# A change to a kernel

A Trainium2 kernel in Tile for eight cores. Each change is traced through the code before it is run; then its result is given, and at the end why.

## The inputs

From the reference program:

~~~python
D_MODEL = 1024
BATCH = 1
SEQ = 1024
DEPTH = 1
SSM_D_INNER = D_MODEL
SSM_HEAD_DIM = 64
SSM_HEADS = SSM_D_INNER // SSM_HEAD_DIM
SSM_GROUPS = 4
SSM_STATE = 128
SSM_CONV = 4
SSM_CHUNK = 128
SSM_CONV_DIM = SSM_D_INNER + 2 * SSM_GROUPS * SSM_STATE
ATT_D = D_MODEL
ATT_HEAD_DIM = 64
ATT_HEADS = ATT_D // ATT_HEAD_DIM
ATT_BLOCK = 128
RMS_EPS = 1e-6
IN_SPLITS = (SSM_D_INNER, SSM_CONV_DIM, SSM_HEADS, ATT_D, ATT_D, ATT_D, ATT_HEADS, ATT_D, D_MODEL, D_MODEL)
IN_COLS = SSM_D_INNER + SSM_CONV_DIM + SSM_HEADS + 4 * ATT_D + ATT_HEADS + 2 * D_MODEL
kernel_name = 'hybrid_ssd_fox_gated_merge'
_drawn_inputs = setup_float32
def setup_float32(seed: int = 0) -> dict:
    key = jax.random.key(0)
    ks = jax.random.split(key, 16)
    f32 = jnp.float32
    nl = DEPTH
    nrm = jax.random.normal
    x = nrm(ks[0], (BATCH, SEQ, D_MODEL), f32)
    pre_norm_g = 1.0 + 0.05 * nrm(ks[1], (nl, D_MODEL), f32)
    w_in = nrm(ks[2], (nl, D_MODEL, IN_COLS), f32) * D_MODEL ** -0.5
    conv_w = nrm(ks[3], (nl, SSM_CONV, SSM_CONV_DIM), f32) * SSM_CONV ** -0.5
    conv_b = 0.02 * nrm(ks[4], (nl, SSM_CONV_DIM), f32)
    dt0 = jnp.exp(jax.random.uniform(ks[5], (nl, SSM_HEADS), f32, minval=math.log(1e-3), maxval=math.log(1e-1)))
    dt_bias = dt0 + jnp.log(-jnp.expm1(-dt0))
    a_log = jnp.log(jax.random.uniform(ks[6], (nl, SSM_HEADS), f32, minval=1.0, maxval=16.0))
    d_skip = 1.0 + 0.1 * nrm(ks[7], (nl, SSM_HEADS), f32)
    ssm_norm_g = 1.0 + 0.05 * nrm(ks[8], (nl, SSM_D_INNER), f32)
    fgate_b = jax.random.uniform(ks[9], (nl, ATT_HEADS), f32, minval=1.0, maxval=4.0)
    w_branch_ssm = nrm(ks[10], (nl, SSM_D_INNER, D_MODEL), f32) * SSM_D_INNER ** -0.5
    w_branch_att = nrm(ks[11], (nl, ATT_D, D_MODEL), f32) * ATT_D ** -0.5
    w_out = nrm(ks[12], (nl, D_MODEL, D_MODEL), f32) * D_MODEL ** -0.5
    post_norm_g = 1.0 + 0.05 * nrm(ks[13], (nl, D_MODEL), f32)
    return {'x': x, 'pre_norm_g': pre_norm_g, 'w_in': w_in, 'conv_w': conv_w, 'conv_b': conv_b,
            'dt_bias': dt_bias, 'a_log': a_log, 'd_skip': d_skip, 'ssm_norm_g': ssm_norm_g,
            'fgate_b': fgate_b, 'w_branch_ssm': w_branch_ssm, 'w_branch_att': w_branch_att,
            'w_out': w_out, 'post_norm_g': post_norm_g}
def setup_float32(seed=0):
    import zlib
    import numpy as np
    out = dict(_drawn_inputs(seed))
    spreads = {}
    factors = {'conv_b': 2.977}
    for name, (base, spread) in spreads.items():
        noise = np.random.default_rng([zlib.crc32(name.encode()), seed]).standard_normal(out[name].shape)
        drawn = base * np.exp(spread * noise) if base else spread * noise
        out[name] = __import__('jax').numpy.asarray(drawn.astype(out[name].dtype))
    for name, factor in factors.items():
        out[name] = (out[name] * factor).astype(out[name].dtype)
    return out
def setup_inputs():
    return {k: jnp.asarray(v).astype(jnp.bfloat16) for k, v in setup_float32(0).items()}
~~~

## The kernel

This version passes the check below.

~~~python
from contextlib import ExitStack
import concourse.bass as bass
import concourse.tile as tile
from concourse import mybir
from concourse.libnrt import PhysicalAddress
from concourse.replica_groups import get_dma_mask_from_physical, logical_to_physical_core_id
F32 = mybir.dt.float32
BF = mybir.dt.bfloat16
ACT = mybir.ActivationFunctionType
ALU = mybir.AluOpType
AX = mybir.AxisListType
T = 1024
KT = 8
EPS = 1e-6
O_Z, O_XS, O_B, O_C, O_DT = 0, 1024, 2048, 2560, 3072
O_Q, O_K, O_V, O_F, O_ZA, O_GS, O_GA = 3088, 4112, 5136, 6160, 6176, 7200, 8224
def input_shard_spec():
    c8 = ("core_a", "core_b", "hbm")
    return {
        "dt_bias": (None, c8),
        "a_log": (None, c8),
        "d_skip": (None, c8),
        "fgate_b": (None, c8),
    }
class Ordered:
    def __init__(self, tc, engine):
        self._tc, self._engine = tc, engine
    def __getattr__(self, name):
        call = getattr(self._engine, name)
        def issue(*args, **kwargs):
            return self._tc.keep_in_program_order(call(*args, **kwargs))
        return issue
def kernel(tc: tile.TileContext, ins: dict, outs: list) -> None:
    nc = tc.nc
    pe, dve, act, pool, sp = (Ordered(tc, e) for e in (nc.tensor, nc.vector, nc.scalar, nc.gpsimd, nc.sync))
    win, out, x2 = ins["w_in"][0], outs[0], ins["x"][0]
    pid = nc.partition_id()
    grp = pid // 2
    bc = (pid % 2) * 512 + grp * 128
    groups = [list(range(8))]
    with (
        tc.sbuf_pool(name="sb", bufs=1) as sb,
        tc.psum_pool(name="ps", bufs=1) as ps,
        ExitStack() as exchanges,
    ):
        _n = [0]
        def S(shape, dt=BF, tag=None, bufs=1):
            _n[0] += 1
            return sb.tile(shape, dt, name=f"t{_n[0]}", tag=tag or f"t{_n[0]}", bufs=bufs)
        def P(tag, shape, dt):
            _n[0] += 1
            return ps.tile(list(shape), dt, name=f"p{_n[0]}", tag=tag, bufs=2)
        def P1(shape=(128, 512), dt=F32):
            return P("b1", shape, dt)
        def PM(shape=(128, 512), dt=F32):
            return P("mm", shape, dt)
        def P2(shape=(128, 1024), dt=F32):
            return P("b2", shape, dt)
        def load_cols(off, n, idx, width=None, tag=None):
            t = S([128, KT, width or n], tag=tag)
            sp.dma_start(out=t[:, :, 0:n], in_=win[:, bass.ds(idx * n + off, n)].rearrange("(k p) c -> p k c", p=128))
            return t
        xb = [S([128, 1024], BF, tag=f"pk{b}", bufs=2) for b in range(8)]
        rows_g = S([8, 128])
        rows = S([18, 128])
        act.dma_start(out=rows_g[:], in_=ins["pre_norm_g"][0].rearrange("(k p) -> k p", p=128))
        for b in range(8):
            sp.dma_start(out=xb[b][:], in_=x2[b * 128:(b + 1) * 128, :])
        wv = S([128, KT, 132])
        hp = S([128, 6])
        for i, off in enumerate((O_DT, O_F)):
            sp.dma_start(out=wv[:, :, 128 + 2 * i:130 + 2 * i], in_=win[:, bass.ds(pid * 2 + off, 2)].rearrange("(k p) c -> p k c", p=128))
        sp.dma_start(out=wv[:, :, 0:128], in_=win[:, bass.ds(pid * 128 + O_V, 128)].rearrange("(k p) c -> p k c", p=128))
        w_q = load_cols(O_Q, 128, pid, tag="w_q")
        for i, nm_ in enumerate(("dt_bias", "fgate_b", "a_log")):
            sp.dma_start(out=hp[:, 2 * i:2 * i + 2], in_=ins[nm_][0:1, :].to_broadcast([128, 2]))
        sp.dma_start(out=rows[0:8, :], in_=ins["ssm_norm_g"][0].rearrange("(k p) -> k p", p=128))
        for i, cols in enumerate((bass.ds(pid * 128, 128), bass.ds(bc + 1024, 128))):
            sp.dma_start(out=rows[8 + 4 * i:12 + 4 * i, :], in_=ins["conv_w"][0][:, cols])
            sp.dma_start(out=rows[16 + i:17 + i, :], in_=ins["conv_b"][0:1, cols])
        w_k = load_cols(O_K, 128, pid, tag="w_k")
        dsk16 = S([128, 1])
        for h in range(2):
            sp.dma_start(out=dsk16[h * 64:(h + 1) * 64, :], in_=ins["d_skip"][0:1, h:h + 1].to_broadcast([64, 1]))
        w_bc = S([128, KT, 128], tag="w_B")
        sp.dma_start(out=w_bc[:], in_=win[:, bass.ds(bc + O_B, 128)].rearrange("(k p) c -> p k c", p=128))
        w_xs = load_cols(O_XS, 128, pid, tag="w_xs")
        w_z = load_cols(O_Z, 128, pid, tag="w_z")
        w_za = load_cols(O_ZA, 128, pid, tag="w_za")
        w_g = S([128, KT, 2048], tag="w_g")
        for k in range(0, KT, 2):
            sp.dma_start(out=w_g[:, k:k + 2, :], in_=win[k * 128:(k + 2) * 128, O_GS:O_GS + 2048].rearrange("(k p) c -> p k c", p=128))
        w_bs = S([128, KT, 1024], tag="w_bs")
        w_ba = S([128, KT, 1024])
        for t, nm_ in ((w_bs, "w_branch_ssm"), (w_ba, "w_branch_att")):
            for k in range(0, KT, 4):
                sp.dma_start(out=t[:, k:k + 4, :], in_=ins[nm_][0][k * 128:(k + 4) * 128, :].rearrange("(k p) c -> p k c", p=128))
        x_own = [[S([128, 256]) for _ in range(2)] for _ in range(2)]
        pg_b = S([128, 256])
        for j in range(4):
            js = slice(j * 32, (j + 1) * 32)
            for c in range(2):
                for i in range(2):
                    sp.dma_start(out=x_own[c][i][js, :], in_=x2[bass.ds(pid * 64 + c * 512 + i * 32, 32), j * 256:(j + 1) * 256])
            sp.dma_start(out=pg_b[js, :], in_=ins["post_norm_g"][0:1, j * 256:(j + 1) * 256].to_broadcast([32, 256]))
        ident = S([128, 128])
        tri = S([128, 128])
        mask_qk = S([128, 128])
        mask_kq = S([128, 128])
        for t in (ident, tri, mask_qk, mask_kq):
            dve.memset(t[:], 0.0)
        pool.affine_select(out=ident[:], in_=ident[:], compare_op=ALU.not_equal, fill=1.0, base=0, pattern=[[-1, 128]], channel_multiplier=1)
        warm_w = S([128, 512])
        dve.memset(warm_w[:], 0.0)
        nhalf = S([128, 8], F32)
        dve.memset(nhalf[:], -0.5)
        warm = S([128, 1], F32)
        dve.memset(warm[:], 0.0)
        act.activation(warm[:], warm[:], ACT.Sqrt)
        eps = S([128, 2], F32)
        dve.memset(eps[:, 0:1], EPS)
        dve.memset(eps[:, 1:2], 4 * EPS)
        ones = S([128, 128])
        dve.memset(ones[:], 1.0)
        vx = S([128, 8, 2, 65])
        dve.memset(vx[:, :, :, 64], 1.0)
        lfc = [S([128, 2, 9, 2], F32) for _ in range(2)]
        for t in lfc:
            dve.memset(t[:, 1, 0, :], 0.0)
        csr = S([128, 128])
        dve.memset(csr[:], 0.0)
        nfs = S([128, 2, 8, 4])
        dve.memset(nfs[:, :, :, 3], 1.0)
        nm = [S([128, 8, 4]) for _ in range(2)]
        for h in range(2):
            dve.memset(nm[h][:, :, 0:3], 1.0)
        raws = [S([128, 3 + T], tag=f"raw{i}") for i in range(2)]
        for r_ in raws:
            dve.memset(r_[:, 0:3], 0.0)
        QA = [S([128, T]) for _ in range(2)]
        KA = [S([128, T]) for _ in range(2)]
        ys_r = S([128, 8, 128])
        ya_r = [S([128, 8, 64]) for _ in range(2)]
        BC = S([128, 2, T])
        cc = exchanges.enter_context(tc.collective(replica_groups=groups, shared_outs=[BC[:], ys_r[:], ya_r[0][:], ya_r[1][:]], sems=4))
        pw = PM()
        def warm_up(n):
            for _ in range(n):
                pe.matmul(pw[:], lhsT=warm_w[:, 0:128], rhs=warm_w[:], start=True, stop=True)
        warm_up(11)
        hT = S([128, KT, T], tag="hT")
        ssx = S([128, 8], F32)
        rsx = S([128, 8], F32)
        junk_a = S([128, 1024], tag="junk")
        junk_v = S([128, 1024], tag="yt")
        smalls = S([128, 32], F32)
        def sq_a(b):
            act.activation(junk_a[:], xb[b][:], ACT.Square, accum_out=ssx[:, b:b + 1])
        def sq_v(b):
            dve.scalar_tensor_tensor(out=junk_v[:], in0=xb[b][:], scalar=1.0, in1=xb[b][:], op0=ALU.mult, op1=ALU.mult, accum_out=ssx[:, b:b + 1])
        def rstd(b):
            sl = slice(b, b + 2)
            act.activation(rsx[:, sl], ssx[:, sl], ACT.Sqrt, scale=1.0 / 1024, bias=eps[:, 0:1])
            dve.reciprocal(rsx[:, sl], rsx[:, sl])
        def scale(b):
            dve.tensor_scalar(out=xb[b][:], in0=xb[b][:], scalar1=rsx[:, b:b + 1], scalar2=None, op0=ALU.mult)
        def transposes(half, k, on_act):
            pt = (P1, P2, PM)[k % 3]((128, 512), BF)
            for j in range(4):
                pe.transpose(pt[:, j * 128:(j + 1) * 128], xb[half * 4 + j][:, k * 128:(k + 1) * 128], ident[:])
            dst = hT[:, k, half * 512:(half + 1) * 512]
            if on_act:
                act.activation(dst, pt[:], ACT.Copy, scale=smalls[:, k:k + 1])
            else:
                dve.tensor_scalar(out=dst, in0=pt[:], scalar1=smalls[:, k:k + 1], scalar2=None, op0=ALU.mult)
        u = S([128, 8, 4], F32)
        def vproj(b):
            pv = (PM if b % 2 else P1)()
            for k in range(KT):
                pe.matmul(pv[:, 0:132], lhsT=hT[:, k, b * 128:(b + 1) * 128], rhs=wv[:, k, :], start=(k == 0), stop=(k == KT - 1))
            act.copy(vx[:, b, :, 0:64], pv[:, 0:128].rearrange("p (h d) -> p h d", h=2))
            act.copy(u[:, b, :], pv[:, 128:132])
        def proj_part(p, w, half, ks):
            for k in ks:
                pe.matmul(p[:], lhsT=w[:, k, :], rhs=hT[:, k, half * 512:(half + 1) * 512], start=(k == 0), stop=(k == KT - 1))
        def proj(w, half):
            p = PM()
            proj_part(p, w, half, range(KT))
            return p
        def qproj(half):
            sl = slice(half * 512, (half + 1) * 512)
            p = proj(w_q, half)
            act.activation(QA[0][0:64, sl], p[0:64, :], ACT.Copy, scale=0.125)
            dve.tensor_scalar(out=QA[1][0:64, sl], in0=p[64:128, :], scalar1=0.125, scalar2=None, op0=ALU.mult)
        def k_evac(p, half):
            sl = slice(half * 512, (half + 1) * 512)
            act.copy(KA[0][0:64, sl], p[0:64, :])
            act.copy(KA[1][0:64, sl], p[64:128, :])
        sq_a(0)
        sq_v(1)
        sq_a(2)
        sq_v(3)
        rstd(0)
        psm = P1()
        pe.matmul(psm[:, 0:8], lhsT=rows_g[:], rhs=ident[0:8, 0:8], start=True, stop=True)
        act.copy(smalls[:, 0:8], psm[:, 0:8])
        warm_up(3)
        scale(0)
        rstd(2)
        sq_a(4)
        sq_a(5)
        for b in range(1, 4):
            scale(b)
        for k in range(8):
            transposes(0, k, k in (0, 3, 6))
        sq_a(6)
        sq_v(7)
        rstd(4)
        rstd(6)
        scale(4)
        scale(5)
        for b in range(4):
            vproj(b)
        act.activation(warm[:], warm[:], ACT.Exp)
        scale(6)
        scale(7)
        pool.affine_select(out=tri[:], in_=tri[:], compare_op=ALU.is_gt, fill=1.0, base=0, pattern=[[-1, 128]], channel_multiplier=1)
        for h in range(2):
            pool.memset(QA[h][64:67, :], 1.0)
        pool.affine_select(out=mask_qk[:], in_=mask_qk[:], compare_op=ALU.is_ge, fill=-1e30, base=0, pattern=[[-1, 128]], channel_multiplier=1)
        pool.affine_select(out=mask_kq[:], in_=mask_kq[:], compare_op=ALU.is_ge, fill=-1e30, base=0, pattern=[[1, 128]], channel_multiplier=-1)
        qproj(0)
        for k in range(4):
            transposes(1, k, k in (0, 3))
        pk0 = PM()
        proj_part(pk0, w_k, 0, range(4))
        for k in range(4, 8):
            transposes(1, k, k in (4, 6))
        psm = PM()
        pe.matmul(psm[:, 0:18], lhsT=rows[:], rhs=ident[0:18, 0:18], start=True, stop=True)
        for b in range(4, 8):
            vproj(b)
        dve.tensor_copy(smalls[:, 8:26], psm[:, 0:18])
        dg = S([128, 8, 128])
        for i in (4, 5, 6, 7, 0, 1, 2, 3):
            pool.tensor_scalar(out=dg[:, i, :], in0=ident[:], scalar1=smalls[:, 16 + i:17 + i], scalar2=None, op0=ALU.mult)
        quarter = S([128, 32], F32)
        dve.tensor_reduce(out=quarter[:], in_=ident[:].rearrange("p (g t) -> p t g", t=32), op=ALU.add, axis=AX.X)
        sel = S([128, 16])
        dve.tensor_tensor(out=sel[:], in0=ident[:, 0:16], in1=ident[:, 32:48], op=ALU.add)
        dve.tensor_tensor(out=sel[:], in0=sel[:], in1=ident[:, 64:80], op=ALU.add)
        same_t = S([128, 128], F32)
        pool.tensor_copy(same_t[:].rearrange("p (g t) -> p g t", t=32), quarter[:].unsqueeze(1).to_broadcast([128, 4, 32]))
        dsk = S([128, 1], F32)
        pool.tensor_copy(dsk[:], dsk16[:])
        dve.tensor_tensor(out=u[:], in0=u[:], in1=hp[:, 0:4].unsqueeze(1).to_broadcast([128, 8, 4]), op=ALU.add)
        ua = S([128, 32], F32)
        uf = u[:].rearrange("p b c -> p (b c)")
        act.activation(ua[:], uf, ACT.Abs)
        act.activation(ua[:], ua[:], ACT.Exp, scale=-1.0)
        aexp = S([128, 2], F32)
        act.activation(aexp[:], hp[:, 4:6], ACT.Exp)
        act.activation(ua[:], ua[:], ACT.Ln, bias=1.0)
        proj_part(pk0, w_k, 0, range(4, 8))
        k_evac(pk0, 0)
        ua3 = ua[:].rearrange("p (b c) -> p b c", c=4)
        dt = S([128, 8, 2], F32)
        lf = lfc[0][:, 0, 0:8, :]
        da = S([128, 8, 2], F32)
        dve.scalar_tensor_tensor(out=dt[:], in0=u[:, :, 0:2], scalar=0.0, in1=ua3[:, :, 0:2], op0=ALU.max, op1=ALU.add)
        dve.scalar_tensor_tensor(out=lf, in0=u[:, :, 2:4], scalar=0.0, in1=ua3[:, :, 2:4], op0=ALU.min, op1=ALU.subtract)
        for h in range(2):
            dve.tensor_scalar(out=da[:, :, h], in0=dt[:, :, h], scalar1=aexp[:, h:h + 1], scalar2=-1.0, op0=ALU.mult, op1=ALU.mult)
        daf = da[:].rearrange("p b h -> p (b h)")
        dtf = dt[:].rearrange("p b h -> p (b h)")
        def split_steps(src, shape, parts):
            res = [S([128] + shape) for _ in range(parts)]
            rest = [src] + [S([128] + shape, F32)[:] for _ in range(parts - 1)]
            steps = []
            for i in range(parts):
                steps.append(lambda i=i: dve.tensor_copy(res[i][:], rest[i]))
                if i + 1 < parts:
                    steps.append(lambda i=i: dve.tensor_tensor(out=rest[i + 1], in0=rest[i], in1=res[i][:], op=ALU.subtract))
            return res, steps
        def prefix_steps():
            steps = [lambda: dve.tensor_copy(lfc[1][:, 1, 1:9, :], lfc[0][:, 0, 0:8, :])]
            cur = 1
            for d in (1, 2, 4):
                a, b = lfc[cur][:, 1], lfc[1 - cur][:, 1]
                steps.append(lambda a=a, b=b, d=d: (
                    dve.tensor_copy(b[:, 1:1 + d, :], a[:, 1:1 + d, :]),
                    dve.tensor_tensor(out=b[:, 1 + d:9, :], in0=a[:, 1 + d:9, :], in1=a[:, 1:9 - d, :], op=ALU.add)))
                cur = 1 - cur
            return steps
        def alternate(x, y):
            for i in range(max(len(x), len(y))):
                for z in (x, y):
                    if i < len(z):
                        z[i]()
        d2, d_steps = split_steps(daf, [16], 2)
        alternate(d_steps, prefix_steps())
        qproj(1)
        act.activation(warm[:], warm[:], ACT.Exp)
        pk1 = proj(w_k, 1)
        pcr = P1()
        for i in range(2):
            pe.matmul(pcr[0:16, 0:128], lhsT=d2[i][:], rhs=tri[:], start=(i == 0), stop=(i == 1))
        pcs = P1()
        for i in range(2):
            pe.matmul(pcs[:, 0:16], lhsT=tri[:], rhs=d2[i][:], start=(i == 0), stop=(i == 1))
        k_evac(pk1, 1)
        crest = S([128, 128], F32)
        l3, l_steps = split_steps(lfc[0][:, :, 0:8, :].rearrange("p a b h -> p a (b h)"), [2, 16], 3)
        alternate([
            lambda: dve.tensor_copy(csr[0:16, :], pcr[0:16, 0:128]),
            lambda: dve.tensor_tensor(out=crest[0:16, :], in0=pcr[0:16, 0:128], in1=csr[0:16, :], op=ALU.subtract),
            lambda: dve.tensor_copy(csr[32:48, :], crest[0:16, :]),
            lambda: dve.tensor_tensor(out=crest[0:16, :], in0=crest[0:16, :], in1=csr[32:48, :], op=ALU.subtract),
            lambda: dve.tensor_copy(csr[64:80, :], crest[0:16, :]),
        ], l_steps)
        cs = S([128, 16], F32)
        dve.tensor_copy(cs[:], pcs[:, 0:16])
        def forget_rows():
            pf = P1()
            for a, t in enumerate((tri, ones)):
                for i in range(3):
                    pe.matmul(pf[:, 0:16], lhsT=t[:], rhs=l3[i][:, a, :], start=(a == 0 and i == 0), stop=(a == 1 and i == 2))
            nf = [pf[:, 0:16].rearrange("p (b h) -> p h b", h=2)] + [S([128, 2, 8], F32)[:] for _ in range(2)]
            dve.tensor_scalar(out=nfs[:, :, :, 0], in0=nf[0], scalar1=-1.0, scalar2=None, op0=ALU.mult)
            dve.scalar_tensor_tensor(out=nf[1], in0=nf[0], scalar=-1.0, in1=nfs[:, :, :, 0], op0=ALU.mult, op1=ALU.subtract)
            dve.tensor_copy(nfs[:, :, :, 1], nf[1])
            dve.tensor_tensor(out=nf[2], in0=nf[1], in1=nfs[:, :, :, 1], op=ALU.subtract)
            dve.tensor_copy(nfs[:, :, :, 2], nf[2])
        seg = S([128, 2, T], F32, tag="seg")
        ecs = S([128, 2, T])
        te = S([128, 16], F32)
        dec = S([128, 16], F32)
        def decays(h, half):
            pb = P1()
            for c4 in range(4):
                c = half * 4 + c4
                pe.matmul(pb[:, c4 * 128:(c4 + 1) * 128], lhsT=sel[0:80, c * 2 + h:c * 2 + h + 1].to_broadcast([80, 128]), rhs=csr[0:80, :], start=True, stop=True)
            act.activation(ecs[:, h, half * 512:(half + 1) * 512], pb[:], ACT.Exp)
            for c4 in range(4):
                c = half * 4 + c4
                j = c * 2 + h
                dve.tensor_scalar(out=seg[:, h, c * 128:(c + 1) * 128], in0=pb[:, c4 * 128:(c4 + 1) * 128], scalar1=cs[:, j:j + 1], scalar2=0.0, op0=ALU.subtract, op1=ALU.min)
            ends = pb[:].rearrange("p (c l) -> p c l", l=128)[:, :, 127]
            cs_v = cs[:].rearrange("p (c h) -> p h c", h=2)[:, h, half * 4:(half + 1) * 4]
            dve.tensor_tensor(out=te[:].rearrange("p (c h) -> p h c", h=2)[:, h, half * 4:(half + 1) * 4], in0=ends, in1=cs_v, op=ALU.subtract)
            dve.tensor_copy(dec[:].rearrange("p (c h) -> p h c", h=2)[:, h, half * 4:(half + 1) * 4], ends)
        def to_rows(dst, cols):
            pr = P2((128, 512))
            for b in range(4):
                for g in range(2):
                    pe.matmul(pr[g * 64:g * 64 + 4, b * 128:(b + 1) * 128], lhsT=cols(g * 4 + b), rhs=ident[:], start=True, stop=True)
            for g in range(2):
                act.copy(dst[64:68, g * 512:(g + 1) * 512], pr[g * 64:g * 64 + 4, :])
        def frow(h):
            to_rows(KA[h], lambda b: nfs[:, h, b, :])
        def raw(i, w, half):
            p = proj(w, half)
            act.copy(raws[i][:, 3 + half * 512:3 + (half + 1) * 512], p[:])
        xsT, bcT = S([128, T]), S([128, T])
        BT, CT = BC[:, 0, :], BC[:, 1, :]
        pconv = {}
        def convs(i):
            for half in range(2):
                pc = pconv[i, half] = PM()
                for j in range(4):
                    pe.matmul(pc[:], lhsT=dg[:, i * 4 + j, :], rhs=raws[i][:, j + half * 512:j + half * 512 + 512], start=(j == 0), stop=(j == 3))
        def silus(i):
            for half in range(2):
                act.activation((xsT, bcT)[i][:, half * 512:(half + 1) * 512], pconv[i, half][:], ACT.Silu, bias=smalls[:, 24 + i:25 + i])
        szT = S([128, T])
        szaT = S([128, T])
        def gateproj(w, o, half):
            p = proj(w, half)
            act.activation(o[:, half * 512:(half + 1) * 512], p[:], ACT.Silu)
        def maxpass(h, qb):
            p = P2()
            w = (qb + 1) * 128
            for c0 in range(0, w, 512):
                c1 = min(w, c0 + 512)
                last = c1 == w
                pe.matmul(p[:, c0:c1], lhsT=QA[h][0:67, qb * 128:(qb + 1) * 128], rhs=KA[h][0:67, c0:c1], start=True, stop=not last)
                if last:
                    pe.matmul(p[:, qb * 128:w], lhsT=ident[:], rhs=mask_qk[:], start=False, stop=True)
            dve.tensor_reduce(out=nm[h][:, qb, 3:4], in_=p[:, 0:w], op=ALU.max, axis=AX.X, negate=True)
        def maxrow(h):
            to_rows(QA[h], lambda b: nm[h][:, b, :])
        steps = [(h, qb) for h in range(2) for qb in range(8)]
        def maxsteps(n):
            for _ in range(n):
                maxpass(*steps.pop(0))
        raw(1, w_bc, 0)
        forget_rows()
        decays(0, 0)
        raw(1, w_bc, 1)
        frow(0)
        decays(0, 1)
        raw(0, w_xs, 0)
        maxsteps(1)
        decays(1, 0)
        frow(1)
        convs(1)
        decays(1, 1)
        maxsteps(2)
        decay = S([128, 2, T], tag="dcy")
        act.activation(te[:], te[:], ACT.Exp)
        act.activation(dec[:], dec[:], ACT.Exp)
        for h in range(2):
            act.activation(decay[:, h, :], seg[:, h, :], ACT.Exp)
        w2 = S([128, 16], F32)
        dve.tensor_tensor(out=w2[:], in0=te[:], in1=dtf, op=ALU.mult)
        silus(1)
        for arm in tc.SwitchCoreId([mybir.EngineType.Pool]):
            rank, arrivals = arm.logical % 8, 0
            me = logical_to_physical_core_id(arm.logical, arm.node_id_4)
            for member in (arm.logical, arm.logical - rank + (rank ^ 1)):
                phys = logical_to_physical_core_id(member, arm.node_id_4)
                dst = PhysicalAddress.from_phys(phys, node_id=arm.node_id_4)
                cc.remote_dma(BC[:, rank % 2, :], bcT[:], remote_sem=cc.sems[3], pid=dst.pnc, routing_id=dst.rid, dma_engine_mask=get_dma_mask_from_physical(arm.pa.phys, phys))
                arrivals += bin(get_dma_mask_from_physical(phys, me)).count("1")
            cc.wait_inc(cc.sems[3], arrivals, acquire=[BC[:]])
        maxsteps(2)
        raw(0, w_xs, 1)
        maxsteps(2)
        convs(0)
        silus(0)
        maxsteps(1)
        gateproj(w_z, szT, 0)
        maxrow(0)
        hown = S([128, KT, 128], tag="raw0")
        for c in range(2):
            dve.tensor_copy(hown[:, :, c * 64:(c + 1) * 64], hT[:, :, bass.ds(pid * 64 + c * 512, 64)])
        ptx = P1((128, 1024), BF)
        for c in range(8):
            pe.transpose(ptx[:, c * 128:(c + 1) * 128], xsT[:, c * 128:(c + 1) * 128], ident[:])
        xdt = S([128, 16, 64], tag="w_xs")
        xde = S([128, 16, 64], tag="w_B")
        px3 = ptx[:].rearrange("p (c f) -> p c f", f=64)
        dve.tensor_tensor(out=xde[:], in0=px3, in1=w2[:].unsqueeze(2).to_broadcast([128, 16, 64]), op=ALU.mult)
        maxsteps(1)
        dve.tensor_tensor(out=xdt[:], in0=px3, in1=dtf.unsqueeze(2).to_broadcast([128, 16, 64]), op=ALU.mult)
        ptb = P1((128, 1024), BF)
        for c in range(8):
            pe.transpose(ptb[:, c * 128:(c + 1) * 128], BT[:, c * 128:(c + 1) * 128], ident[:])
        Bt = S([128, 1024], tag="w_C")
        act.copy(Bt[:], ptb[:])
        gateproj(w_z, szT, 1)
        maxsteps(1)
        G, CE = decay, ecs
        for h in range(2):
            pool.tensor_tensor(out=CE[:, h, :], in0=CT, in1=ecs[:, h, :], op=ALU.mult)
        cbm = S([128, T], tag="w_q")
        for half in range(2):
            pcb = P1()
            for c4 in range(4):
                c = half * 4 + c4
                pe.matmul(pcb[:, c4 * 128:(c4 + 1) * 128], lhsT=BT[:, c * 128:(c + 1) * 128], rhs=CT[:, c * 128:(c + 1) * 128], start=True, stop=True)
            dve.tensor_tensor(out=cbm[:, half * 512:(half + 1) * 512].rearrange("p (c l) -> p c l", l=128), in0=pcb[:].rearrange("p (c l) -> p c l", l=128), in1=tri[:].unsqueeze(1).to_broadcast([128, 4, 128]), op=ALU.mult)
        gateproj(w_za, szaT, 0)
        psts = [P1(), P1()]
        for c in range(8):
            pe.matmul(psts[c // 4][:, (c % 4) * 128:(c % 4 + 1) * 128], lhsT=Bt[:, c * 128:(c + 1) * 128], rhs=xde[:, 2 * c:2 * c + 2, :].rearrange("p a b -> p (a b)"), start=True, stop=True)
        prevf = S([128, 8, 128], F32, tag="seg")
        prevb = S([128, 8, 128], tag="w_k")
        dve.tensor_copy(prevf[:, 1, :], psts[0][:, 0:128])
        maxsteps(2)
        for c in range(2, 8):
            for h in range(2):
                hs = slice(h * 64, (h + 1) * 64)
                j = (c - 1) * 2 + h
                dve.scalar_tensor_tensor(out=prevf[:, c, hs], in0=prevf[:, c - 1, hs], scalar=dec[:, j:j + 1], in1=psts[(c - 1) // 4][:, (c - 1) % 4 * 128 + h * 64:(c - 1) % 4 * 128 + (h + 1) * 64], op0=ALU.mult, op1=ALU.add)
        gateproj(w_za, szaT, 1)
        act.activation(warm[:], warm[:], ACT.Exp)
        act.copy(prevb[:, 1:8, :], prevf[:, 1:8, :])
        maxsteps(2)
        for h in range(2):
            dve.tensor_tensor(out=G[:, h, :], in0=cbm[:], in1=decay[:, h, :], op=ALU.mult)
        tg = S([128, 16, 128], tag="tgate")
        def gate(q):
            p = PM()
            for j in range(4):
                m = q * 4 + j
                for k in range(KT):
                    pe.matmul(p[:, j * 128:(j + 1) * 128], lhsT=w_g[:, k, m * 128:(m + 1) * 128], rhs=hown[:, k, :], start=(k == 0), stop=(k == KT - 1))
            act.activation(tg[:, q * 4:(q + 1) * 4, :], p[:].rearrange("p (a b) -> p a b", b=128), ACT.Tanh, scale=0.5)
        oa = S([128, 8, 128])
        yaT = [S([128, 512], tag=f"ya{c}") for c in range(2)]
        Pk = {}
        pos = {}
        def scores(c, h, pr):
            p = P2()
            e0 = max(0, pr * 256 - c * 512)
            diag = pr * 256 >= c * 512
            for i in range(2):
                kb = 2 * pr + i
                f0 = e0 + 128 * i if diag else e0
                pe.matmul(p[:, i * 512 + f0:(i + 1) * 512], lhsT=KA[h][0:68, kb * 128:(kb + 1) * 128], rhs=QA[h][0:68, c * 512 + f0:(c + 1) * 512], start=True, stop=not diag)
                if diag:
                    pe.matmul(p[:, i * 512 + f0:i * 512 + f0 + 128], lhsT=ident[:], rhs=mask_kq[:], start=False, stop=True)
            tag = pr + 2 * h if c == 0 else (pr + 4 * (1 - h))
            e = S([128, 1024], BF, tag=f"pk{tag}", bufs=2)
            if diag:
                for i in range(2):
                    act.activation(e[:, i * 512 + e0 + 128 * i:(i + 1) * 512], p[:, i * 512 + e0 + 128 * i:(i + 1) * 512], ACT.Exp)
            else:
                act.activation(e[:], p[:], ACT.Exp)
            Pk[c, h, pr] = e
        def pv(c, h, qbs):
            if (c, h) not in pos:
                pos[c, h] = P1((128, 4, 65))
            po = pos[c, h]
            for qb in qbs:
                for kb in range(qb + 1):
                    o = (kb % 2) * 512 + (qb - 4 * c) * 128
                    pe.matmul(po[:, qb % 4, :], lhsT=Pk[c, h, kb // 2][:, o:o + 128], rhs=vx[:, kb, h, :], start=(kb == 0), stop=(kb == qb))
            if qbs[-1] % 4 < 3:
                return
            rec = S([128, 4], F32, tag="rec", bufs=2)
            dve.reciprocal(rec[:], po[:, :, 64])
            dve.tensor_tensor(out=oa[:, 4 * c:4 * c + 4, h * 64:(h + 1) * 64], in0=po[:, :, 0:64], in1=rec[:].unsqueeze(2).to_broadcast([128, 4, 64]), op=ALU.mult)
        def send_att(c):
            pt = P1((128, 512), BF)
            for j in range(4):
                pe.transpose(pt[:, j * 128:(j + 1) * 128], oa[:, 4 * c + j, :], ident[:])
            dve.tensor_tensor(out=yaT[c][:], in0=pt[:], in1=szaT[:, c * 512:(c + 1) * 512], op=ALU.mult)
            cc.remote_dma_broadcast_einops(ya_r[c][:], yaT[c][:], remote_sem=cc.sems[1 + c], rearrange="R p (S t) -> S p R t")
            cc.wait_inc(cc.sems[1 + c], 16, acquire=[ya_r[c][:]])
        yT = S([128, 8, 2, 64], tag="w_z")
        def ssd_out(half):
            py = P1()
            for h in range(2):
                hs = slice(h * 64, (h + 1) * 64)
                for c4 in range(4):
                    c = half * 4 + c4
                    o = py[hs, c4 * 128:(c4 + 1) * 128]
                    pe.matmul(o, lhsT=xdt[:, 2 * c + h, :], rhs=G[:, h, c * 128:(c + 1) * 128], start=True, stop=(c == 0))
                    if c > 0:
                        pe.matmul(o, lhsT=prevb[:, c, hs], rhs=CE[:, h, c * 128:(c + 1) * 128], start=False, stop=True)
            sl = slice(half * 512, (half + 1) * 512)
            yt = S([128, 512], tag="yt")
            dve.scalar_tensor_tensor(out=yt[:], in0=xsT[:, sl], scalar=dsk[:, 0:1], in1=py[:], op0=ALU.mult, op1=ALU.add)
            dve.tensor_tensor(out=yT[:, :, half, :], in0=yt[:].rearrange("p (s t) -> p s t", t=64), in1=szT[:, sl].rearrange("p (s t) -> p s t", t=64), op=ALU.mult)
        w_o = S([128, KT, 1024], tag="hT")
        for k in range(0, KT, 4):
            sp.dma_start(out=w_o[:, k:k + 4, :], in_=ins["w_out"][0][k * 128:(k + 4) * 128, :].rearrange("(k p) c -> p k c", p=128))
        gate(0)
        scores(0, 0, 0)
        maxsteps(1)
        gate(1)
        maxsteps(1)
        scores(0, 0, 1)
        ssd_out(0)
        ssd_out(1)
        cc.remote_dma_broadcast_einops(ys_r[:], yT[:].rearrange("p s c t -> p (s c t)"), remote_sem=cc.sems[0], rearrange="R p (S t) -> S p R t")
        cc.wait_inc(cc.sems[0], 16, acquire=[ys_r[:]])
        maxrow(1)
        scores(1, 0, 0)
        pv(0, 0, [0, 1, 2, 3])
        gate(2)
        scores(1, 0, 1)
        scores(0, 1, 0)
        sq = S([128, 8, 128], tag="w_B")
        dve.tensor_tensor(out=sq[:], in0=ys_r[:], in1=ys_r[:], op=ALU.mult)
        pss = PM()
        for g in range(4):
            for i in range(2):
                pe.matmul(pss[:, g:g + 1], lhsT=sq[:, 2 * g + i, :], rhs=ones[:, 0:1], start=(i == 0), stop=(i == 1))
        rg4 = S([128, 4], F32)
        dve.tensor_scalar(out=rg4[:], in0=pss[:, 0:4], scalar1=1.0 / 256, scalar2=EPS, op0=ALU.mult, op1=ALU.add)
        pool.tensor_tensor(out=rg4[:], in0=rg4[:], in1=nhalf[:, 0:4], op=ALU.pow)
        gate(3)
        rdg = S([128, 4, 128], tag="yt")
        for g in range(4):
            dve.tensor_scalar(out=rdg[:, g, :], in0=ident[:], scalar1=rg4[:, g:g + 1], scalar2=None, op0=ALU.mult)
        rg = PM()
        for g in range(4):
            pe.matmul(rg[:, g * 128:(g + 1) * 128], lhsT=ones[:], rhs=rdg[:, g, :], start=True, stop=True)
        yn = S([128, 8, 128], tag="w_C")
        for r in range(8):
            dve.scalar_tensor_tensor(out=yn[:, r, :], in0=ys_r[:, r, :], scalar=smalls[:, 8 + r:9 + r], in1=rg[:, (r // 2) * 128:(r // 2 + 1) * 128], op0=ALU.mult, op1=ALU.mult)
        scores(0, 1, 1)
        scores(1, 0, 2)
        pv(0, 1, [0, 1, 2, 3])
        scores(1, 0, 3)
        ms = S([128, 8, 128], tag="w_q")
        def ssm_branch(half):
            p = PM()
            for j in range(4):
                m = half * 4 + j
                for k in range(KT):
                    pe.matmul(p[:, j * 128:(j + 1) * 128], lhsT=w_bs[:, k, m * 128:(m + 1) * 128], rhs=yn[:, k, :], start=(k == 0), stop=(k == KT - 1))
            sl = slice(half * 4, (half + 1) * 4)
            dve.scalar_tensor_tensor(out=ms[:, sl, :], in0=tg[:, sl, :], scalar=1.0, in1=p[:].rearrange("p (a b) -> p a b", b=128), op0=ALU.add, op1=ALU.mult)
        ssm_branch(0)
        send_att(0)
        scores(1, 1, 0)
        pv(1, 0, [4, 5])
        scores(1, 1, 1)
        pv(1, 0, [6, 7])
        scores(1, 1, 2)
        scores(1, 1, 3)
        act.activation(warm[:], warm[:], ACT.Sqrt)
        ssm_branch(1)
        mT = [[S([128, 4, 64], tag=f"mT{c}{i}") for i in range(2)] for c in range(2)]
        def att_branch(c, half):
            p = PM((128, 4, 64))
            for j in range(4):
                m = half * 4 + j
                for k in range(KT):
                    pe.matmul(p[:, j, :], lhsT=w_ba[:, k, m * 128:(m + 1) * 128], rhs=ya_r[c][:, k, :], start=(k == 0), stop=(k == KT - 1))
            ts = slice(c * 64, (c + 1) * 64)
            t = mT[c][half]
            dve.scalar_tensor_tensor(out=t[:], in0=tg[:, 8 + half * 4:12 + half * 4, ts], scalar=1.0, in1=p[:], op0=ALU.add, op1=ALU.mult)
            dve.tensor_tensor(out=t[:], in0=t[:], in1=ms[:, half * 4:(half + 1) * 4, ts], op=ALU.add)
        pv(1, 1, [4, 5, 6, 7])
        att_branch(0, 0)
        send_att(1)
        exchanges.close()
        of = [[S([128, 256], tag=f"of{c}{i}") for i in range(2)] for c in range(2)]
        pos_o = {}
        def out_proj(c, i, half):
            if half == 0:
                pos_o[c, i] = P1((128, 256))
            po = pos_o[c, i]
            for k in range(half * 4, half * 4 + 4):
                for j in range(4):
                    pe.matmul(po[j * 32:(j + 1) * 32, :], lhsT=mT[c][half][:, k % 4, i * 32:(i + 1) * 32], rhs=w_o[:, k, j * 256:(j + 1) * 256], start=(k == 0), stop=(k == KT - 1))
        sss, rss = {}, {}
        def square(c, i):
            sss[c, i] = S([128, 1], F32)
            act.activation(junk_a[:, 0:256], pos_o[c, i][:], ACT.Square, accum_out=sss[c, i][:])
        def row_scale(c, i):
            rs = rss[c, i] = S([128, 1], F32)
            pq = P2((128, 4))
            pe.matmul(pq[:, 0:1], lhsT=same_t[:], rhs=sss[c, i][:], start=True, stop=True)
            act.activation(rs[:], pq[:, 0:1], ACT.Sqrt, scale=1.0 / 1024, bias=eps[:, 1:2])
            dve.reciprocal(rs[:], rs[:])
        def post_norm(c, i):
            t = S([128, 256], BF, tag="rc", bufs=2)
            dve.scalar_tensor_tensor(out=t[:], in0=pos_o[c, i][:], scalar=rss[c, i][:, 0:1], in1=pg_b[:], op0=ALU.mult, op1=ALU.mult)
            dve.tensor_tensor(out=of[c][i][:], in0=t[:], in1=x_own[c][i][:], op=ALU.add)
        o_r = S([128, 4, 8, 256], tag="w_g")
        scrap = S([1, 64])
        def send(cc, c, i):
            o2 = out[0][c * 512:(c + 1) * 512, :].rearrange("(r s t) f -> s t r f", s=2, t=32)[i]
            last = c == 1 and i == 1
            engines = [mybir.EngineType.Pool, mybir.EngineType.SP] + ([mybir.EngineType.Activation] if last else [])
            for arm in tc.SwitchCoreId(engines):
                rank = arm.logical % 8
                phys = logical_to_physical_core_id(arm.logical - rank, arm.node_id_4)
                dst = PhysicalAddress.from_phys(phys, node_id=arm.node_id_4)
                mask = get_dma_mask_from_physical(arm.pa.phys, phys)
                sem = cc.sems[2 * c + i]
                cc.remote_dma(o_r[:, 2 * c + i, rank, :], of[c][i][:], remote_sem=sem, pid=dst.pnc, routing_id=dst.rid, dma_engine_mask=mask)
                if rank == 0:
                    arrivals = sum(
                        bin(get_dma_mask_from_physical(logical_to_physical_core_id(arm.logical + r, arm.node_id_4), phys)).count("1")
                        for r in range(8)
                    )
                    cc.wait_inc(sem, arrivals, acquire=[o_r[:, 2 * c + i]])
                    for j in range(4):
                        q = nc.scalar if last and j % 2 else nc.sync
                        q.dma_start(out=o2[:, :, j * 256:(j + 1) * 256], in_=o_r[j * 32:(j + 1) * 32, 2 * c + i, :, :])
                elif rank == 7 and not last:
                    for j in range(4):
                        nc.sync.dma_start(out=scrap[0:1, j * 16:(j + 1) * 16], in_=x2[0:1, 0:16])
        with tc.collective(replica_groups=groups, shared_outs=[o_r[:]], sems=4) as cc:
            att_branch(0, 1)
            out_proj(0, 0, 0)
            out_proj(0, 0, 1)
            square(0, 0)
            out_proj(0, 1, 0)
            row_scale(0, 0)
            out_proj(0, 1, 1)
            square(0, 1)
            post_norm(0, 0)
            send(cc, 0, 0)
            att_branch(1, 0)
            row_scale(0, 1)
            post_norm(0, 1)
            send(cc, 0, 1)
            att_branch(1, 1)
            out_proj(1, 0, 0)
            out_proj(1, 0, 1)
            square(1, 0)
            out_proj(1, 1, 0)
            row_scale(1, 0)
            out_proj(1, 1, 1)
            square(1, 1)
            post_norm(1, 0)
            send(cc, 1, 0)
            row_scale(1, 1)
            post_norm(1, 1)
            send(cc, 1, 1)
~~~

## The check

Each version is built for the chip and then run in the instruction-level simulator with its race detector on. The run must end, and the outputs must be finite and agree with the reference within bounds. A version can fail by a data race, a semaphore race, a deadlock, NaN or inf, wrong values, a read of memory that it has not written, or a refusal by the build. The simulator fills memory that was never written with NaN and refuses most reads of bytes that still belong to an earlier tile. Tile gives a tile its slot at its first write; tiles of one tag take their slots in the order in which the code first writes them, while other ready work may be reordered; a deadlock over slots is found when the kernel is built.

## Change 1, to the kernel above

~~~diff
--- before.py
+++ after.py
@@ -366,7 +366,7 @@
         pconv = {}
         def convs(i):
             for half in range(2):
-                pc = pconv[i, half] = PM()
+                pc = pconv[i, half] = (PM if half else P1)()
                 for j in range(4):
                     pe.matmul(pc[:], lhsT=dg[:, i * 4 + j, :], rhs=raws[i][:, j + half * 512:j + half * 512 + 512], start=(j == 0), stop=(j == 3))
         def silus(i):
@@ -393,6 +393,7 @@
         def maxsteps(n):
             for _ in range(n):
                 maxpass(*steps.pop(0))
+        decay = S([128, 2, T], tag="dcy")
         raw(1, w_bc, 0)
         forget_rows()
         decays(0, 0)
@@ -402,17 +403,17 @@
         raw(0, w_xs, 0)
         maxsteps(1)
         decays(1, 0)
+        act.activation(decay[:, 0, :], seg[:, 0, :], ACT.Exp)
+        raw(0, w_xs, 1)
         frow(1)
-        convs(1)
         decays(1, 1)
         maxsteps(2)
-        decay = S([128, 2, T], tag="dcy")
         act.activation(te[:], te[:], ACT.Exp)
         act.activation(dec[:], dec[:], ACT.Exp)
-        for h in range(2):
-            act.activation(decay[:, h, :], seg[:, h, :], ACT.Exp)
+        act.activation(decay[:, 1, :], seg[:, 1, :], ACT.Exp)
         w2 = S([128, 16], F32)
         dve.tensor_tensor(out=w2[:], in0=te[:], in1=dtf, op=ALU.mult)
+        convs(1)
         silus(1)
         for arm in tc.SwitchCoreId([mybir.EngineType.Pool]):
             rank, arrivals = arm.logical % 8, 0
@@ -423,8 +424,6 @@
                 cc.remote_dma(BC[:, rank % 2, :], bcT[:], remote_sem=cc.sems[3], pid=dst.pnc, routing_id=dst.rid, dma_engine_mask=get_dma_mask_from_physical(arm.pa.phys, phys))
                 arrivals += bin(get_dma_mask_from_physical(phys, me)).count("1")
             cc.wait_inc(cc.sems[3], arrivals, acquire=[BC[:]])
-        maxsteps(2)
-        raw(0, w_xs, 1)
         maxsteps(2)
         convs(0)
         silus(0)
~~~

### Trace

1. The diff, in order.
- `convs`: the half 0 accumulator moves from tag "mm" to tag "b1"; half 1 stays on "mm".
- `decay = S([128, 2, T], tag="dcy")` is declared earlier, with the same tag, shape and size.
- `act.activation(decay[:, 0, :], seg[:, 0, :], ACT.Exp)` now follows `decays(1, 0)`; the head 1 exponent stays after `decays(1, 1)`, unrolled.
- `raw(0, w_xs, 1)` moves before `frow(1)`.
- `convs(1)` moves to just before `silus(1)`.
- After the core exchange, one `maxsteps(2)` and the old `raw(0, w_xs, 1)` are deleted. The `maxsteps(2)` that followed them stays.

2. PSUM slots for `convs`. "b1" has 2 one-bank slots, "mm" 2, and "b2" 2 of two banks, so 2 + 2 + 4 = 8 banks. A `[128, 512]` F32 tile is 2048 bytes, one bank, so the new tag fits. Can the new order starve a slot? Before `convs(1)` the last "b1" tiles are the `pb` of `decays(1, 0)` and `decays(1, 1)`, and their readers (the `ecs` activation and the DVE subtractions and copies) precede it in code and need nothing later. The "mm" tiles of the four `raw` calls are freed by `act.copy`. `silus(1)` frees both conv tiles, and `silus(0)` frees the next pair before `ptx` asks for "b1". No wait points forward, so no cycle.

3. Accumulation in `convs`. Four matmuls with `start=(j == 0)` cover one tile in its own bank, so each chain clears only its own bits, as the Trainium skill's PSUM page describes for the zero region. The chain closes with `stop=(j == 3)`, and `pconv[i, half]` carries the right tile to `silus`.

4. The early exponent. Does `seg[:, 0, :]` exist by then? `decays(0, 0)` writes columns 0 to 511 of head 0 and `decays(0, 1)` writes 512 to 1023; both precede `decays(1, 0)`. Head 1 is complete after `decays(1, 1)`, before `decay[:, 1, :]` is computed. `prevf` takes tag "seg" much later. The move closes.

5. The moved `raw(0, w_xs, 1)`. It reads `hT` half 1, filled by `transposes(1, k, ...)`, and writes `raws[0][:, 515:1027]`. `convs(0)` reads it afterwards: half 0 with j = 3 reads 3 to 514, half 1 with j = 0 reads 512 to 1023. `xdt` reuses "w_xs" and `hown` reuses "raw0" later in code. `convs(1)` reads `raws[1]`, already written by `raw(1, w_bc, 0)` and `raw(1, w_bc, 1)`. These orders hold.

6. The deleted `maxsteps(2)`. `steps` lists (0,0) to (0,7), then (1,0) to (1,7). `maxrow(0)` needs all eight of head 0. Counts before it in the old code: 1, 2, 2, 2, 1 = 8. In the new code: 1 after `raw(0, w_xs, 0)`, 2 after `decays(1, 1)`, 2 after the exchange, 1 after `silus(0)` = 6. So only qb 0 to 5 have run. Is the missing pair restored somewhere? No added line calls `maxsteps` or `maxpass`.

7. What `maxrow(0)` then reads. `to_rows(QA[h], lambda b: nm[h][:, b, :])` uses `cols(g * 4 + b)`; with g = 1, b = 2 and 3 it loads `nm[0][:, 6, :]` and `nm[0][:, 7, :]`, four columns each. `dve.memset(nm[h][:, :, 0:3], 1.0)` covers columns 0 to 2. Column 3 is written only by `dve.tensor_reduce(out=nm[h][:, qb, 3:4], ...)` in `maxpass`. For qb 6 and 7 that has not been issued. `nm` has its own tag, so no former tile lies under those bytes: they were never written.

8. Could reordering rescue it? The next call, `maxsteps(1)` after `xde`, pops (0,6) after `maxrow(0)` in code. Its write to `nm[0]` is a write after the read, so Tile holds it behind the matmul. Every schedule reads the unwritten bytes. The matmul against `ident` would then spread NaN into `pr`, on to `QA[0][67, 768:1024]`, and into `scores(1, 0, ...)`.

9. Head 1 repeats the fault. Calls after `maxrow(0)` are 1, 1, 2, 2, 1, 1 = 8, which now run (0,6), (0,7) and (1,0) to (1,5). `maxrow(1)` therefore also reads unwritten `nm[1][:, 6:8, 3]`. The list never empties early, so `steps.pop(0)` raises nothing.

10. Exchange and semaphores. `cc.sems[3]` with its arrivals and `acquire=[BC[:]]` is untouched, and `bcT` is still written by `silus(1)` before the send. Nothing there fails first.

11. Ranking: steps 2 to 5 and 10 leave no fault. Step 7 is certain on every schedule and comes first in `maxrow(0)`; NaN in the scores is its consequence. The forecast is a read of never-written memory in `nm[0]`, with NaN as the alternative label for the same event.

Verdict before the run: it reads memory that it has not written, or goes out of bounds (chance of passing: 2 in 100).

### Result

The version read memory that it had not written, or went out of bounds.

~~~text
concourse.bass_interp.WorkerFailure: Worker process crashed during simulation: 1 (exit code 1), 2 (exit code 1), 3 (exit code 1), 4 (exit code 1), 5 (exit code 1), 6 (exit code 1), 7 (exit code 1), 8 (exit code 1)
Worker 1 raised RuntimeError: Attempt to read data for sbuf tensor t42_223 (id: 47) accessed memory that's partially uninitialized
(The other workers' errors are in this exception's `raised`, and on stderr.)
~~~

## Trying a fix

Steps 6 and 7 found this fault. Counting the `S` and `P` calls makes t42 in t42_223 the tile `nm[0]`, and "partially uninitialized" fits column 3 of qb 6 and 7. Restoring two steps before `maxrow(0)` mends `maxrow(1)` too, as step 9 requires.

~~~diff
--- before.py
+++ after.py
@@ -425,5 +425,5 @@
                 arrivals += bin(get_dma_mask_from_physical(phys, me)).count("1")
             cc.wait_inc(cc.sems[3], arrivals, acquire=[BC[:]])
-        maxsteps(2)
+        maxsteps(4)
         convs(0)
         silus(0)
~~~

The calls before `maxrow(0)` now give 1 + 2 + 4 + 1 = 8, and the eight afterwards complete head 1, so both `nm` tiles are full when read. Four passes in a row share the two "b2" slots, each freed by its own DVE reduction, which waits for nothing later. The moved projection, convolutions and exponent keep their producers and readers in order. A slot or race fault hidden by the first crash remains a small risk. Chance of passing: 94 in 100.

The patched version passed the check.

The pass confirms that two more steps ahead of `maxrow(0)` are enough, in the simulator; the patched version was not run on a chip. The patch cures the fault and keeps every move of Change 1. It gives up only the smaller count before `maxrow(0)`, by grouping four passes after the exchange. Another place to mend is before `convs(1)`, where `frow(0)` has already filled the rows that head 0 needs; no run tested it.

## Why change 1 failed

The rule comes from the check: bytes must be written before they are read. In the kernel before the change, the counts ahead of `maxrow(0)` added up to eight, so every slice had its column 3 by then. Tile keeps a read and a write of the same bytes in the order of the code; it does not bring a write forward past a read that the code places before it.

On a chip (not run) leftover bytes would become the shift in `QA[0][67, 768:1024]`. A moderate finite shift cancels when `pv` divides by the row sum; a huge one or a NaN would not. The result would rest on leftovers, so the fault is real.

The trace in hindsight. The forecast was right. Step 6 decided it with the recount 6 against 8, and steps 7 and 8 took it to the read in `maxrow(0)`. Step 9's second fault, at `maxrow(1)`, follows from the code but was not reached in the failing run; the patched version lacks it, since the eight calls after `maxrow(0)` now run (1,0) to (1,7). The PSUM and exchange doubts of steps 2, 3 and 10 concern lines that the patched version keeps, and it passed the simulator. The NaN spread in step 8 was not seen, as the read itself was refused.

To carry over. When a change moves or deletes calls that consume a shared work list by count, such as `maxsteps`, add up the counts ahead of each consumer that reads the whole result.
